# A change to a kernel

A Trainium2 kernel in raw Bass. Each change is traced through the code before it is run; then its result is given, and at the end why.

## The inputs

From the reference program:

~~~python
D_MODEL = 1024
BATCH = 1
SEQ = 1024
DEPTH = 1
CHUNK = 64
HEAD_DIM = 64
RWKV_WIDTH = D_MODEL // 2
RWKV_HEADS = RWKV_WIDTH // HEAD_DIM
ATTN_WIDTH = D_MODEL - RWKV_WIDTH
ATTN_HEADS = ATTN_WIDTH // HEAD_DIM
KV_HEADS = 2
GQA_GROUP = ATTN_HEADS // KV_HEADS
KV_WIDTH = KV_HEADS * HEAD_DIM
WINDOW = 128
WINDOW_CHUNKS = WINDOW // CHUNK
DECAY_LORA = 64
AAA_LORA = 64
GATE_LORA = 128
D_FF = -(-8 * D_MODEL // (3 * 256)) * 256
NORM_EPS = 1e-6
GN_EPS = 64e-5
L2_EPS = 1e-12
NEG_INF = -1e30
RWKV_IN_WIDTH = 3 * RWKV_WIDTH + DECAY_LORA + AAA_LORA + GATE_LORA
IN_WIDTH = RWKV_IN_WIDTH + ATTN_WIDTH + 2 * KV_WIDTH
kernel_name = "hybrid_rwkv7_swa_sink_alibi_block"
_drawn_inputs = setup_inputs
def setup_inputs(seed: int = 0) -> dict:
    key = jax.random.key(seed)
    ks = jax.random.split(key, 24)
    nrm = lambda k, shape, s: jax.random.normal(k, shape, jnp.float32) * s
    L = DEPTH
    return {
        "x": nrm(ks[0], (BATCH, SEQ, D_MODEL), 1.0),
        "norm_mix_g": 1.0 + nrm(ks[1], (L, D_MODEL), 0.02),
        "w_in": nrm(ks[2], (L, D_MODEL, IN_WIDTH), D_MODEL ** -0.5),
        "mu_shift": jax.random.uniform(ks[3], (L, RWKV_IN_WIDTH), jnp.float32),
        "w0": nrm(ks[4], (L, RWKV_WIDTH), 0.5),
        "w_up": nrm(ks[5], (L, DECAY_LORA, RWKV_WIDTH), DECAY_LORA ** -0.5),
        "a0": nrm(ks[6], (L, RWKV_WIDTH), 0.5),
        "a_up": nrm(ks[7], (L, AAA_LORA, RWKV_WIDTH), AAA_LORA ** -0.5),
        "g_up": nrm(ks[8], (L, GATE_LORA, RWKV_WIDTH), GATE_LORA ** -0.5),
        "k_k": 0.85 + nrm(ks[9], (L, RWKV_WIDTH), 0.05),
        "k_a": 1.0 + nrm(ks[10], (L, RWKV_WIDTH), 0.05),
        "r_k": nrm(ks[11], (L, RWKV_HEADS, HEAD_DIM), 0.1),
        "gn_g": 1.0 + nrm(ks[12], (L, RWKV_WIDTH), 0.02),
        "gn_b": nrm(ks[13], (L, RWKV_WIDTH), 0.02),
        "sinks": nrm(ks[14], (L, ATTN_HEADS), 1.0),
        "w_out": nrm(ks[15], (L, D_MODEL, D_MODEL), D_MODEL ** -0.5),
        "norm_ffn_g": 1.0 + nrm(ks[16], (L, D_MODEL), 0.02),
        "w_gate_up": nrm(ks[17], (L, D_MODEL, 2 * D_FF), D_MODEL ** -0.5),
        "w_down": nrm(ks[18], (L, D_FF, D_MODEL), D_FF ** -0.5),
        "norm_final_g": 1.0 + nrm(ks[19], (D_MODEL,), 0.02),
    }
def setup_inputs(seed=0):
    import zlib
    import numpy as np
    out = dict(_drawn_inputs(seed))
    spreads = {}
    factors = {'norm_mix_g': 3.053,
     'k_k': 36.311,
     'gn_g': 21.847,
     'gn_b': 21.98,
     'sinks': 25.272,
     'norm_ffn_g': 4.128,
     'norm_final_g': 8.056}
    for name, (base, spread) in spreads.items():
        noise = np.random.default_rng([zlib.crc32(name.encode()), seed]).standard_normal(out[name].shape)
        drawn = base * np.exp(spread * noise) if base else spread * noise
        out[name] = __import__('jax').numpy.asarray(drawn.astype(out[name].dtype))
    for name, factor in factors.items():
        out[name] = (out[name] * factor).astype(out[name].dtype)
    return out
~~~

## The kernel

This version passes the check below. Parts that the changes do not touch are left out, as marked.

~~~python
from contextlib import ExitStack
import numpy as np
import concourse.bass as bass
from concourse import mybir
ALU = mybir.AluOpType
ACT = mybir.ActivationFunctionType
AX_X = mybir.AxisListType.X
F32 = mybir.dt.float32
F32R = mybir.dt.float32r
U32 = mybir.dt.uint32
P = 128
T = 1024
D = 1024
NT = T // P
KD = D // P
HD = 64
H = 8
NP = H // 2
# ... lines 19 to 21 left out
NIN = NRW + NAT
FF = 2816
HALF = 512
# ... lines 25 to 27 left out
BAND = 192
DECAY = float(np.exp(-0.5))
# ... lines 30 to 32 left out
NEG = -1e30
LEVELS = [16, 32]
C_ID, C_CUM, C_UP, C_LID, C_LEV, C_BLK, C_ONE, C_PAIR, C_END = np.cumsum([0, P, P + 4, 2 * P, 2 * P, 2 * P, P, P, 4]).tolist()
R_MU, R_A0, R_KK, R_KA, R_RK, R_GG, R_GB, R_N1, R_N2, R_END = np.cumsum(
    [0, NRW, NP, NP, NP, NP, NP, NP, KD, KD]).tolist()
def constants():
# ... lines 39 to 52 left out
    c[:, C_PAIR:C_PAIR + 2] = s // HD == np.arange(2)[None, :]
    return c
def alibi():
    q, k = np.arange(P)[:, None], np.arange(BAND)[None, :] - HD
    seen = (k // HD <= q // HD) & (k // HD >= q // HD - 1)
# ... lines 58 to 64 stand in the diff
    root = ExitStack()
    def sem(name):
        return root.enter_context(nc.semaphore(name))
    BASE = (nc.sbuf_base + 31) // 32 * 32
    K = 1024
    def at(name, kb, shape, dt=F32):
        return nc.alloc_sbuf_tensor_at(name, shape, dt, offset=BASE + int(kb * K))
# ... lines 72 to 77 left out
    with root:
        bank = [root.enter_context(nc.psum_tensor(f"bank{b}", [P, HALF], F32)) for b in range(8)]
        full = [sem(f"bank_full{b}") for b in range(8)]
        free = [sem(f"bank_free{b}") for b in range(8)]
        class Jobs:
            base = [0] * 8
            def __init__(self, table, ahead=(), late=()):
                table = list(table) + list(ahead) + list(late)
                self.ahead, self.late = dict(ahead), dict(late)
                self.bank_of, self.nth, self.per = dict(table), {}, [0] * 8
                for job, b in table:
                    self.nth[job] = self.per[b]
                    self.per[b] += 1
                self.start = list(Jobs.base)
                for _, b in ahead:
                    self.start[b] += 1
            def end(self, tiles):
                self.last = tiles - 1
                for b in range(8):
                    Jobs.base[b] += self.per[b] * tiles
            def before(self, job, t):
                b = self.bank_of[job]
                n = self.start[b] + self.nth[job]
                if isinstance(t, int):
                    if t == -1 and job in self.ahead:
                        n += sum(other == b for other in self.late.values())
                    if t == self.last and job in self.late:
                        n -= sum(other == b for other in self.ahead.values())
                return t * self.per[b] + n
            def claim(self, pe, job, t):
                b = self.bank_of[job]
                pe.wait_ge(free[b], self.before(job, t))
                return bank[b]
            def done(self, mm, job):
                mm.then_inc(full[self.bank_of[job]], 1)
            def result(self, eng, job, t):
                b = self.bank_of[job]
                eng.wait_ge(full[b], self.before(job, t) + 1)
                return bank[b]
            def emptied(self, eng, job, t):
                eng.wait_ge(free[self.bank_of[job]], self.before(job, t) + 1)
            def read(self, ins, job):
                ins.then_inc(free[self.bank_of[job]], 1)
        class Order:
            def __init__(self, eng, name):
                self.eng, self.sem, self.n, self.turn, self.per = eng, sem(name), 0, 0, 0
            def __call__(self, ins):
                ins.then_inc(self.sem, 1)
                self.n += 1
                self.eng.wait_ge(self.sem, self.turn + self.n)
# ... lines 128 to 132 left out
            def leave(self, tiles):
                assert self.n == self.origin + self.per
                self.n, self.turn, self.per = self.origin + self.per * tiles, 0, 0
# ... lines 136 to 142 stand in the diff
        ones = cst[:, C_ONE:C_ONE + P]
        arv = at("arv", 8, [P, 16, T])
        rkv, kkn = arv[:, 0:12, :], arv[:, 12:16, :]
        rT, kT, vT = rkv[:, 0:4, :], rkv[:, 4:8, :], rkv[:, 8:12, :]
        hhi, hlo = at("hhi", 56, [P, KD, T], F32R), at("hlo", 88, [P, KD, T], F32R)
        wg = at("wg", 120, [P, 2, T])
# ... lines 149 to 159 left out
        ab = at("ab", 72, [P, NP, T])
        sq = at("sq", 180.5, [P, T])
        sgo = at("sgo", 180.5, [P, 2, W])
        w_upz = at("w_upz", 184.5, [P, W])
# ... lines 164 to 170 stand in the diff
        st8 = at("st8", 148.5, [P, 10, H])
        snk = at("snk", 151.75, [P, H])
        mix = at("mix", 152, [P, 8, T])
        prod = at("prod", 184, [P, 2, HALF])
        sb = [at("scores0", 88, [P, H, BAND]), at("scores1", 197, [P, H, BAND]), at("scores2", 102, [P, H, BAND])]
        rnx = at("rnx", 116, [P, 2, 4, 2, HD])
        sgt0, einv0, ecs0 = at("sgt0", 197, [P, W]), at("einv0", 149.5, [P, NP, P]), small[:, 44:48]
        gT = vT
        KB = at("KB", 88, [P, H, 2, P])
        NB = [at("NB0", 128, [P, H, 2, P]), at("NB1", 96, [P, H, 2, P])]
        Ts1, Ts2 = at("Ts1", 104, [P, H, P]), at("Ts2", 108, [P, H, P])
        X, XT = at("X", 112, [P, H, P]), at("XT", 116, [P, H, P])
        ein, einv = at("ein", 120, [P, NP, P + 1]), at("einv", 123, [P, NP, P])
        bt, kt_, rs_, us_ = (at(n, kb, [P, W]) for n, kb in (("bt", 126), ("kt", 136), ("rs", 138), ("us", 140)))
        S, Sn = at("S", 142, [P, NP, P]), at("Sn", 144, [P, NP, P])
        oc, osq, on = at("oc", 146, [P, H, HD]), at("osq", 148, [P, H, HD]), at("on", 150, [P, H, HD])
        sgt, vtk = at("sgt", 188, [P, W]), at("vtk", 190, [P, W])
        sm = at("sm", 192, [P, 4, H])
# ... lines 189 to 191 left out
        LA, LV, LM, LY = (at(n, kb, [64, w]) for n, kb, w in (("LA", 203, 320), ("LV", 204.25, 320), ("LM", 205.5, 512),
# ... lines 193 to 217 left out
        class Ring:
            def __init__(self, tag, kb):
# ... lines 220 to 223 left out
                self.landed = [sem(f"{tag}_landed{s}") for s in range(2)]
                self.hi_ready = sem(f"{tag}_hi")
                self.lo_ready = sem(f"{tag}_lo")
        class Layer:
# ... lines 228 to 235 left out
            def load(self, sp, s, turn, tile, rows=0, first=False):
                if not first:
                    sp.wait_ge(self.ring.lo_ready, 2 * turn + (2 * self.t0 + s - 1))
# ... lines 239 to 251 left out
            def split_lo(self, dve, s, turn):
                dve.wait_ge(self.ring.hi_ready, 2 * turn + (2 * self.t0 + s + 1))
                dve.tensor_tensor(self.ring.lo[:, s, 0:self.kt, :], self.ring.raw[:, s, 0:self.kt, :],
                                  self.ring.hi[:, s, 0:self.kt, :].bitcast(F32), ALU.subtract
                                  ).then_inc(self.ring.lo_ready, 1)
# ... lines 257 to 261 left out
            def half(self, pe, s, half, turn, ahi, alo, ready=None):
                pe.wait_ge(self.ring.lo_ready, 2 * turn + (2 * self.t0 + s + 1))
# ... lines 264 to 273 left out
            def some(self, pe, s, half, turn, ahi, alo, ks, low, high, ready):
                if low == 0:
                    pe.wait_ge(self.ring.lo_ready, 2 * turn + (2 * self.t0 + s + 1))
# ... lines 277 to 297 left out
        class Halves(Layer):
# ... lines 299 to 304 left out
            def products(self, pe, s, turn, ahi, alo, ready=None):
                pe.wait_ge(self.ring.lo_ready, 2 * turn + (2 * self.t0 + s + 1))
# ... lines 307 to 316 left out
        ring1, ring2 = Ring("ring1", RING1), Ring("ring2", RING2)
        def row(ap):
            return ap.rearrange("p a n -> p (a n)")
        s_cst, s_par = sem("s_cst"), sem("s_par")
        s_x = [sem(f"s_x{k}") for k in range(KD)]
        s_sqk, s_acc1, s_rms1, s_c0, s_dg, s_hh, s_hl = (
            sem(f"s1_{n}") for n in ("sqk", "acc", "rms", "c0", "dg", "hh", "hl"))
        s_w0h, s_w0l = sem("s1_w0h"), sem("s1_w0l")
# ... lines 325 to 328 left out
        IN = Layer(ring1, w_in, KD, NIN // 2 - 2, IN1)
        nsh = NRW // 2
        HEAD = 2
        def stage1_sync(sp):
            for k in range(KD):
                sp.dma_start(xin[:, k, :], x_t[:, k, :]).then_inc(s_x[k], 16)
                if k == 0:
                    sp.dma_start(par[:, :], par_in).then_inc(s_par, 16)
# ... lines 337 to 339 left out
        def stage1_scalar(act):
            def high(k):
                act.wait_ge(s_x[k], 16)
                act.activation(hhi[:, k, :], xin[:, k, :], ACT.Copy, scale=par[:, R_N1 + k:R_N1 + k + 1]).then_inc(s_hh, 1)
            def weights(s):
                act.wait_ge(ring1.landed[s], 16)
                act.activation(ring1.hi[:, s, 0:HEAD, :], ring1.raw[:, s, 0:HEAD, :], ACT.Copy).then_inc(s_w0h, 1)
            def rest(s):
                act.activation(ring1.hi[:, s, HEAD:KD, :], ring1.raw[:, s, HEAD:KD, :], ACT.Copy
                               ).then_inc(ring1.hi_ready, 1)
# ... lines 350 to 367 left out
            ins = act.activation(small[:, 8:16], b[:, 0:NT], ACT.Sqrt, bias=small[:, 32:33], scale=1.0 / D)
            JR.read(ins, "col")
        def stage1_tensor(pe):
# ... lines 371 to 381 left out
            for k in range(4):
                ready(k)
                for s in range(2):
                    if k == 0:
                        pe.wait_ge(s_w0l, s + 1)
                    if k == HEAD:
                        pe.wait_ge(ring1.lo_ready, s + 1)
# ... lines 389 to 410 left out
        def stage1_vector(dve):
            dve.memset(small[:, 32:33], EPS).then_inc(s_c0, 1)
            dve.wait_ge(s_par, 16)
            def low(k):
                dve.wait_ge(s_hh, k + 1)
                dve.scalar_tensor_tensor(hlo[:, k, :], xin[:, k, :], par[:, R_N1 + k:R_N1 + k + 1],
                                         hhi[:, k, :].bitcast(F32), ALU.mult, ALU.subtract).then_inc(s_hl, 1)
            def weights(s):
                dve.wait_ge(s_w0h, s + 1)
                dve.tensor_tensor(ring1.lo[:, s, 0:HEAD, :], ring1.raw[:, s, 0:HEAD, :],
                                  ring1.hi[:, s, 0:HEAD, :].bitcast(F32), ALU.subtract).then_inc(s_w0l, 1)
            def rest(s):
                dve.wait_ge(ring1.hi_ready, s + 1)
                dve.tensor_tensor(ring1.lo[:, s, HEAD:KD, :], ring1.raw[:, s, HEAD:KD, :],
                                  ring1.hi[:, s, HEAD:KD, :].bitcast(F32), ALU.subtract).then_inc(ring1.lo_ready, 1)
# ... lines 426 to 442 left out
            dve.reciprocal(small[:, 16:24], small[:, 8:16]).then_inc(s_rms1, 1)
            dve.wait_ge(s_rms1, 1)
            dve.wait_ge(s_cst, 16)
            for t in range(NT):
                dve.tensor_scalar(dg[:, t, :], ident, small[:, 16 + t:17 + t], None, ALU.mult).then_inc(s_dg, 1)
# ... lines 448 to 451 left out
        s_shift, s_att, s_z2, s_ks = sem("s_shift"), sem("s_att"), sem("s_z2"), sem("s_ks")
        s_wd, s_gd, s_ssp = sem("s_wd"), sem("s_gd"), sem("s_ssp")
        s_aup, s_wup, s_gup, s_sgo, s_vd = sem("s_aup"), sem("s_wup"), sem("s_gup"), sem("s_sgo"), sem("s_vd")
        s_sgd = [sem("s_sgd0"), sem("s_sgd1")]
        s_zd = sem("s_zd")
        s_rnx, s_tm, s_gm = sem("s4_rnx"), sem("s4_tm"), sem("s4_gm")
        s_sqr, s_nrm, s_root, s_rn, s_prod = (sem(f"s4_{n}") for n in ("sq", "nrm", "root", "rn", "prod"))
# ... lines 459 to 461 left out
        def stage2_sync(sp):
# ... lines 463 to 476 left out
            sp.dma_start(a_upz[HD:P, :], a_up[0]).then_inc(s_aup, 16)
            sp.wait_ge(s_shift, NRW + 1)
            sp.dma_start(w_upz[0:HD, :], w_up[0]).then_inc(s_wup, 16)
            sp.dma_start(w0b[:, :], w0.to_broadcast([P, W])).then_inc(s_wup, 16)
# ... lines 481 to 493 left out
        def stage2_gpsimd(pool):
# ... lines 495 to 497 left out
            pool.memset(a_upz[0:HD, :], 0.0).then_inc(s_z2, 1)
# ... lines 499 to 502 left out
        def stage2_scalar(act):
# ... lines 504 to 508 left out
            def squares(p):
                if p:
                    act.wait_ge(s_ssp, p)
                act.activation(sq[:, :], kT[:, p, :], ACT.Square, scale=par[:, R_KK + p:R_KK + p + 1]).then_inc(s_sqr, 1)
# ... lines 513 to 518 left out
            def decay(*tiles):
                for n in tiles:
                    VT.emptied(act, f"sg{n}", 0)
                    act.activation(sgo[:, n % 2, :], sgo[:, n % 2, :], ACT.Sigmoid).then_inc(s_sgo, 1)
            act.wait_ge(s_shift, NRW + 1)
            act.activation(wg[0:HD, 0, :], wg[0:HD, 0, :], ACT.Tanh).then_inc(s_wd, 1)
            act.activation(wg[:, 1, :], wg[:, 1, :], ACT.Sigmoid).then_inc(s_gd, 1)
# ... lines 526 to 545 left out
        def stage2_vector(dve):
            order = Order(dve, "shift_order")
# ... lines 548 to 568 left out
            for i, layer in enumerate((IN0, IN1)):
                order.tile(i, 2)
# ... lines 571 to 574 left out
            with dve.Fori(2, nsh - 1) as i:
                order.tile(i, 2)
# ... lines 577 to 601 left out
            def decay(*tiles):
                for n in tiles:
# ... lines 604 to 606 left out
                    VT.read(dve.tensor_tensor(sgo[:, n % 2, :], b[:, :], w0b[:, :], ALU.add), f"sg{n}")
            dve.wait_ge(s_wup, 32)
            IN.split_lo(dve, 0, nsh + 2)
            queries(0, nsh + 1)
            decay(0, 1)
            queries(1, nsh + 1)
            decay(2, 3)
# ... lines 614 to 620 stand in the diff
        def stage2_tensor(pe):
            with pe.Fori(2, nsh) as i:
                for s in range(2):
                    IN.products(pe, s, i, hhi, hlo)
            def values(*tiles):
                for n in tiles:
                    b = VT.claim(pe, f"v{n}", 0)
                    for p in range(NP):
                        mm = pe.transpose(b[:, p * P:(p + 1) * P], vT[:, p, n * P:(n + 1) * P], ident)
                    VT.done(mm, f"v{n}")
            def sums(p):
# ... lines 632 to 638 left out
                mm.then_inc(s_ssp, 1) if p < NP - 1 else VT.done(mm, "ss")
# ... lines 640 to 661 left out
                        pe.wait_ge(s_wup, 32)
                        pe.wait_ge(s_z2, 3)
                    decay(2 * n - 12, 2 * n - 11)
# ... lines 665 to 671 stand in the diff
            def __init__(self, order):
                self.at, count = {}, list(Jobs.base)
                for job, t, b in order:
                    self.at[job, t] = b, count[b]
                    count[b] += 1
                Jobs.base = count
            def claim(self, pe, job, t):
                b, n = self.at[job, t]
                pe.wait_ge(free[b], n)
                return bank[b]
            def done(self, mm, job, t):
                mm.then_inc(full[self.at[job, t][0]], 1)
            def result(self, eng, job, t):
                b, n = self.at[job, t]
                eng.wait_ge(full[b], n + 1)
                return bank[b]
            def bank(self, job, t):
                return bank[self.at[job, t][0]]
            def emptied(self, eng, job, t):
                b, n = self.at[job, t]
# ... lines 692 to 703 stand in the diff
        order3 += [("b0", 0, 2), ("b1", 0, 3), ("b2", 0, 2), ("b3", 0, 3)]
        A = Plan(order3)
        def straight(body):
            for t in range(-2, NT):
                body(t, t >= 0, -1 <= t < NT - 1, t + 2 < NT)
        def unit(n):
            return n % NP, slice(n // NP * HALF, (n // NP + 1) * HALF)
# ... lines 711 to 720 stand in the diff
                sp.dma_start(bass.AP(d_i.tensor, o + T * P, [[8, P], [1, 8]]), pt[:, 0, 0, 0, 0:8]).then_inc(s_zd, 16)
        def stage3_gpsimd(pool):
            IN.J.result(pool, "11", IN.n - 1)
            pool.memset(pt[:, :, :, :, :], 0.0).then_inc(s_z2, 1)
            pool.wait_ge(s_z2, 4)
            for t in range(NT):
                pool.wait_ge(s_rcp, t + 1)
                for h in range(4, H):
                    pool.tensor_scalar(sb[t % 3][:, h, :], sb[t % 3][:, h, :], st8[:, 5 + 4 * (t % 2), h:h + 1], None,
                                       ALU.mult).then_inc(s_pg, 1)
# ... lines 731 to 734 left out
        def stage3_tensor(pe):
            def scores(m, *gs):
                for g in gs:
                    b = [A.claim(pe, f"sc{2 * g + e}", m) for e in range(2)]
                    for i in range(2):
                        for e in range(2):
                            r = slice(HD * e, HD * e + HD)
                            mm = pe.matmul(b[e][:, i * BAND:(i + 1) * BAND], att[r, 2 * g + i, m * P:(m + 1) * P],
                                           kk2[r, g ^ e, m * P:m * P + BAND], start=i == 0, stop=i == 1,
                                           skip_group_check=True)
                            if i:
                                A.done(mm, f"sc{2 * g + e}", m)
            def gates(*ns):
                for n in ns:
                    b = B.claim(pe, f"a{n}", 0)
                    p, c = unit(n)
                    B.done(pe.matmul(b[:, :], a_upz[:, p * P:(p + 1) * P], wg[:, 0, c], start=True, stop=True), f"a{n}")
            pe.wait_ge(s_ks, 32)
# ... lines 753 to 764 stand in the diff
                n, m = t + 1, t + 2
                def transposes(p):
                    if not live:
# ... lines 768 to 770 left out
                    b = A.claim(pe, f"pt{p}", t)
                    for e in range(2):
                        h = 2 * p + e
                        pe.transpose(b[:, e * P:(e + 1) * P], sb[t % 3][:, h, 0:P], ident)
# ... lines 775 to 778 left out
                def values(p):
# ... lines 780 to 788 left out
                    mm.then_inc(s_pv, 1) if p < NP - 1 else A.done(mm, "pv", t)
                if t < -1:
                    return
                if prep:
                    pe.wait_ge(s_rnx, n + 1)
                    b = A.claim(pe, "rn", n)
                    for j in range(4):
                        mm = pe.transpose(b[:, j * P:(j + 1) * P], rnx[:, n % 2, j, :, :].rearrange("p a n -> p (a n)"),
                                          ident)
                    A.done(mm, "rn", n)
# ... lines 799 to 804 stand in the diff
                    pe.wait_ge(s_pn, t + 1)
                    transposes(0)
                if ahead:
# ... lines 808 to 817 left out
                if live:
                    A.claim(pe, "pv", t)
# ... lines 820 to 822 left out
                if t == NT - 3:
                    against(pe, "b", ab, 0, 0)
                transposes(3)
                values(2)
                values(3)
                if t == NT - 3:
# ... lines 829 to 838 stand in the diff
                act.activation(rnx[:, n % 2, :, :, :], v.unsqueeze(3).to_broadcast([P, 4, 2, HD]), ACT.Copy
                               ).then_inc(s_rnx, 1)
            def key_scale(n):
                p, c = unit(n)
# ... lines 843 to 853 stand in the diff
                n = t + 1
                def exps(*hs):
                    if not prep:
                        return
                    k = 2 + 4 * (n % 2)
                    for h in hs:
                        if h == 0:
                            act.wait_ge(s_mx, 2 * n + 2)
                            act.activation(st8[:, k + 2, :], st8[:, k, :], ACT.Exp).then_inc(s_pe, 1)
                        act.activation(sb[n % 3][:, h, :], sb[n % 3][:, h, :], ACT.Exp, bias=st8[:, k + 1, h:h + 1],
                                       accum_out=st8[:, k + 3, h:h + 1]).then_inc(s_pe, 1)
# ... lines 865 to 868 left out
                def copies(p):
# ... lines 870 to 875 left out
                    ins = act.activation(row(pt[0:HD, p % 2, 1, :, :]), b[0:HD, 2 * P:4 * P], ACT.Copy)
# ... lines 877 to 881 left out
                if live:
                    p, c = unit(t)
                    act.wait_ge(s_gm, t + 1)
                    A.read(act.activation(vT[:, p, c], bank[7][:, :], ACT.Copy, scale=par[:, R_GG + p:R_GG + p + 1]), "g", t)
                if n + 1 < NT:
# ... lines 887 to 894 stand in the diff
                copies(0)
                exps(4, 5)
                copies(1)
                exps(6, 7)
                copies(2)
# ... lines 900 to 907 left out
        def stage3_vector(dve):
            order = Order(dve, "prep_order")
# ... lines 910 to 917 stand in the diff
                if live:
                    k = 5 + 4 * (t % 2)
                    pr = sb[t % 3]
                    dve.wait_ge(s_pe, 9 * t + 9)
                    order(dve.tensor_tensor(st8[:, k, :], st8[:, k, :], st8[:, k - 1, :], ALU.add))
                    dve.reciprocal(st8[:, k, :], st8[:, k, :]).then_inc(s_rcp, 1)
                    dve.wait_ge(s_rcp, t + 1)
                    dve.tensor_tensor(pr[:, 0:4, :], pr[:, 0:4, :], st8[:, k, 0:4].unsqueeze(2).to_broadcast([P, 4, BAND]),
                                      ALU.mult).then_inc(s_pn, 1)
                if t == NT - 2:
                    masked(dve, "b", NB[0], 0, 2, 3)
                if prep:
                    b = A.result(dve, "rn", n)
                    A.read(dve.scalar_tensor_tensor(kkn[:, p, c], kT[:, p, c], par[:, R_KK + p:R_KK + p + 1], b[:, :],
                                                    ALU.mult, ALU.mult), "rn", n)
                    A.emptied(dve, "rn", n)
                    dve.wait_ge(s_tm, n + 1)
                    order(dve.tensor_tensor(kT[:, p, c], kT[:, p, c], tm[:, n % 2, :], ALU.mult))
                    if n >= 2:
                        A.result(dve, "bs", n - 2)
# ... lines 938 to 961 stand in the diff
                    b = A.result(dve, "g", n)
                    dve.scalar_tensor_tensor(mix[:, p, c], mix[:, p, c], par[:, R_GB + p:R_GB + p + 1], b[:, :],
# ... lines 964 to 969 stand in the diff
                    dve.wait_ge(s_z5, 2)
                    masked(dve, "b", NB[0], 0, 0, 1)
# ... lines 972 to 975 left out
        IMAGE = H * 8 * IMG
# ... lines 977 to 997 left out
        s_m, s_mlo, s_xr = sem("s_mhi"), sem("s_mlo"), sem("s_xr")
        MIX_ORDER = [4, 5, 6, 7, 0, 1, 2, 3]
        (s_z5, s_seen, s_mix, s_sgt, s_vtk, s_prep, s_fac, s_img, s_lane, s_inv16, s_img2, s_xt, s_S, s_oc, s_osq,
         s_var, s_rstd, s_on, s_r, s_rlow, s_u, s_ulow) = (
            sem(f"s5_{n}") for n in ("zero", "seen", "mix", "sg", "v", "prep", "fac", "image", "lane", "inv16", "image2",
# ... lines 1003 to 1020 left out
        def against(pe, kind, src, t, g):
            pe.wait_ge(s_prep, 4 * t + 4)
            b = [C.claim(pe, f"{kind}{2 * g + e}", t) for e in range(2)]
            for i in range(2):
                for e in range(2):
# ... lines 1026 to 1029 left out
                    if i:
                        C.done(mm, f"{kind}{2 * g + e}", t)
        def exponentials(act, t, *js):
            for j in js:
                b = C.result(act, f"cum{j}", t)
                if t:
                    act.wait_ge(s_prep, 4 * t)
                v = b[:, 0:2 * (P + 1)].rearrange("p (a n) -> p a n", a=2)
                c = slice(2 * j, 2 * j + 2)
                act.activation(ein[:, c, :], v[:, :, :], ACT.Exp, scale=-DECAY)
                act.activation(ecs[:, t, c] if t else ecs0[:, c], v[:, :, P], ACT.Exp, scale=-DECAY)
                if t:
                    act.activation(ems[:, t, c], v[:, :, 0], ACT.Exp, scale=DECAY)
                ins = act.activation((einv if t else einv0)[:, c, :], v[:, :, 1:P + 1], ACT.Exp, scale=DECAY)
                C.read(ins, f"cum{j}", t)
        def prepare(dve, t):
            c = tok(t)
# ... lines 1047 to 1053 stand in the diff
            dve.tensor_tensor(kT[:, :, c], kT[:, :, c], rising[:, :, :], ALU.mult).then_inc(s_prep, 1)
            if t:
                dve.tensor_tensor(facs[:, t, :], ecs[:, t - 1, :] if t > 1 else ecs0, ems[:, t, :], ALU.mult).then_inc(s_fac, 1)
        def mix_high(act, n):
            k = MIX_ORDER[n]
            act.activation(mhi[:, k, :], mix[:, k, :], ACT.Copy).then_inc(s_m, 1)
# ... lines 1060 to 1063 left out
        up = cst[:, C_UP:C_UP + 2 * P].bitcast(U32).unsqueeze(1).to_broadcast([P, 2, 2 * P])
        def masked(dve, kind, m, t, *gs):
            for g in gs:
                h0 = 4 * (g // 2) + g % 2
                b = C.result(dve, f"{kind}{g}", t)
                dve.sem_inc(s_seen, 1)
                ins = dve.copy_predicated(m[:, h0:h0 + 3:2, :, :].rearrange("p h a n -> p h (a n)"), up,
                                          b[:, :].rearrange("p (h n) -> p h n", h=2))
                C.read(ins, f"{kind}{g}", t)
        def stage5_sync(sp):
# ... lines 1074 to 1085 left out
            def scatter(t):
# ... lines 1087 to 1096 left out
                sp.dma_start(X[:, :, :], bass.AP(d_i.tensor, P, [[2 * P, P], [8 * IMG2, H], [1, P]])).then_inc(s_xl, 16)
                if t:
                    C.result(sp, "U", t - 1)
                sp.dma_start(XT[:, :, :], bass.AP(d_i.tensor, 0, [[2 * P, P], [8 * IMG2, H], [1, P]])).then_inc(s_xt, 16)
# ... lines 1101 to 1129 left out
        def stage5_gpsimd(pool):
            cleared(pool, 5, 8)
            pool.wait_ge(s_z5, 8)
            for t in range(NT):
                pool.wait_ge(s_var, t + 1)
                pool.sem_inc(s_seen, 1)
                pool.tensor_scalar(rstd, var, 1.0 / HD, GN_EPS, ALU.mult, ALU.add).then_inc(s_rstd, 1)
                pool.wait_ge(s_rstd, 2 * t + 1)
                pool.tensor_tensor(rstd, rstd, expo, ALU.pow).then_inc(s_rstd, 1)
        def stage5_tensor(pe):
# ... lines 1140 to 1149 left out
            def corners(n, t):
                for g in range(2):
                    b = C.claim(pe, f"t{n}{g}", t)
                    if n == 1:
                        pe.wait_ge(s_xl, 16 * t + 16)
# ... lines 1155 to 1270 left out
        def stage5_scalar(act):
# ... lines 1272 to 1282 left out
            for t in range(NT):
# ... lines 1284 to 1304 left out
                else:
                    C.emptied(act, "S", t)
                    act.wait_ge(s_fac, t + 1)
                    for p in range(NP):
                        ins = act.activation(S[:, p, :], Sn[:, p, :], ACT.Copy, scale=facs[:, t + 1, p:p + 1])
                    ins.then_inc(s_S, 1)
# ... lines 1311 to 1314 left out
        def stage5_vector(dve):
            order = Order(dve, "rec_order")
# ... lines 1317 to 1331 left out
            def lanes(t):
# ... lines 1333 to 1357 left out
                for w, count in ((4, 2), (8, 1)):
                    at_ = [(2 * w * (BLK + 1) * q, w ** 3 * q, w * w * q) for q in range(count)]
                    for o, cu, sq_ in at_:
                        ins = dve.tensor_tensor(cube(cu, w), left(block(LA, o + w, w), w),
# ... lines 1362 to 1365 left out
                    for o, cu, sq_ in at_:
                        ins = dve.tensor_tensor(cube(cu, w), left(block(LV, o, w), w), right(square(sq_, w), w), ALU.mult)
                    order(ins)
                    for o, cu, sq_ in at_:
                        ins = dve.tensor_reduce(block(LV, o + w, w), cube(cu, w), AX_X, ALU.add)
# ... lines 1371 to 1378 left out
            def outputs(t):
# ... lines 1380 to 1384 left out
                dve.tensor_tensor(mix[:, 0:NP, tok(t)], oc[:, :, :].rearrange("p (a b) n -> p a (b n)", a=NP),
                                  mix[:, 0:NP, tok(t)], ALU.add).then_inc(s_mix, 1)
# ... lines 1387 to 1396 left out
            for t in range(NT):
# ... lines 1398 to 1418 left out
                if not last:
# ... lines 1420 to 1422 left out
                    for e in range(2):
                        r = slice(HD * e, HD * e + HD)
                        ins = dve.tensor_tensor(Sn[r, :, r], b[r, :].rearrange("p (a n) -> p a n", a=NP)[:, :, r],
# ... lines 1426 to 1433 left out
                ins = dve.tensor_tensor(oc[:, :, :], o, mean.unsqueeze(2).to_broadcast([P, H, HD]), ALU.subtract)
# ... lines 1435 to 1440 left out
                dve.tensor_reduce(var, osq[:, :, :], AX_X, ALU.add).then_inc(s_var, 1)
# ... lines 1442 to 1446 left out
        s_x1, s_xsq, s_x1hi, s_x1lo, s_acc, s_dg2 = (sem(f"s6_{n}") for n in ("x1", "xsq", "x1hi", "x1lo", "acc", "diag"))
# ... lines 1448 to 1507 left out
        def stage6_scalar(act):
# ... lines 1509 to 1511 left out
            def scaled(k):
                act.wait_ge(s_xs[k], 16)
                act.wait_ge(s_x1lo, k + 1)
                act.activation(x1[:, k, :], x1[:, k, :], ACT.Copy, scale=par[:, R_N2 + k:R_N2 + k + 1]).then_inc(s_xscale, 1)
            for k in range(KD):
# ... lines 1517 to 1519 left out
                act.activation(x1hi[:, k, :], x1[:, k, :], ACT.Copy, scale=par[:, R_N2 + k:R_N2 + k + 1]).then_inc(s_x1hi, 1)
# ... lines 1521 to 1534 left out
        def stage6_vector(dve):
# ... lines 1536 to 1543 left out
            for k in range(KD):
# ... lines 1545 to 1557 left out
                dve.scalar_tensor_tensor(x1lo[:, k, :], x1[:, k, :], par[:, R_N2 + k:R_N2 + k + 1],
                                         x1hi[:, k, :].bitcast(F32), ALU.mult, ALU.subtract).then_inc(s_x1lo, 1)
# ... lines 1560 to 1569 left out
            for t in range(NT):
                dve.tensor_scalar(dg2[:, t, :], ident, rms2[:, t:t + 1], None, ALU.mult).then_inc(s_dg2, 1)
            block_sums(dve, 3, 4)
        s_gat, s_sil, s_hida, s_hidb, s_hh7, s_hl7 = (
            sem(f"s7_{n}") for n in ("gat", "sil", "hid_a", "hid_b", "hh", "hl"))
        s_spill = [sem("s7_spill0"), sem("s7_spill1")]
        s_xs, s_xscale = [sem(f"s7_x1spill{i}") for i in range(KD)], sem("s7_x1scaled")
# ... lines 1577 to 1816 left out
        def stage7_vector(dve):
# ... lines 1818 to 1820 left out
            def gate(f):
                for half, c in enumerate((lows, highs)):
                    b = GUC.J.result(dve, f"0{half}", f)
                    if f:
                        dve.wait_ge(s_sil, 2 * f - 1 + half)
                    GUC.J.read(dve.tensor_tensor(gat[half][:, :], b[:, :], rsb2[:, c], ALU.mult), f"0{half}")
                    GUC.J.emptied(dve, f"0{half}", f)
                    dve.sem_inc(s_gat, 1)
# ... lines 1829 to 1918 left out
            def add(layer, s, turn):
# ... lines 1920 to 1945 left out
        def stage7_tensor(pe):
# ... lines 1947 to 1949 left out
            early, late = slice(0, HALF), slice(HALF, T)
# ... lines 1951 to 2061 left out
        def stage8_vector(dve):
            def add(s, turn):
# ... lines 2064 to 2165 left out
~~~

## The check

Each version is built for the chip and then run in the instruction-level simulator with its race detector on. The run must end, and the outputs must be finite and agree with the reference within bounds. A version can fail by a data race, a semaphore race, a deadlock, NaN or inf, wrong values, a read of memory that it has not written, or a refusal by the build. The simulator fills memory that was never written with NaN and refuses most reads of bytes that still belong to an earlier tile.

## Change 1, to the kernel above

~~~diff
--- before.py
+++ after.py
@@ -58,7 +58,7 @@
     b = np.zeros((P, H * BAND), np.float32)
     for h in range(H):
         slope = np.float32(2.0 ** (-8.0 * (h + 1) / H))
-        b[:, h * BAND:(h + 1) * BAND] = np.where(seen, -slope * np.abs(q - k), NEG) * HD ** 0.5
+        b[:, h * BAND:(h + 1) * BAND] = np.where(seen, -slope * np.abs(q - k), NEG)
     return b
 def hybrid_block(nc, x_t, par_in, w_in, w0, w_up, a_up, g_up, sinks, w_out, w_gate_up, w_down, norm_final_g,
                  consts, bias_in, out):
@@ -136,7 +136,7 @@
         cst = at("cst", 0, [P, C_END])
         par = at("par", 7.0625, [P, R_END])
         small = at("small", 7.375, [P, 128])
-        omka = small[:, 40:40 + NP]
+        omka, half_ka, half_a0 = small[:, 40:40 + NP], small[:, 56:56 + NP], small[:, 60:60 + NP]
         rn = small[:, 64:128]
         ident = cst[:, C_ID:C_ID + P]
         ones_blk = cst[:, C_BLK:C_BLK + P]
@@ -164,7 +164,7 @@
         w0b = at("w0b", 186.5, [P, W])
         a_upz = at("a_upz", 205.5, [P, W])
         gup = at("gup", 94, [P, W])
-        bias = at("bias", 96, [P, H, BAND])
+        bias, bias0 = at("bias", 96, [P, H, BAND]), at("bias0", 152, [P, H, BAND])
         pt = at("pt", 108, [P, 2, 2, 2, P])
         tm = at("tm", 112, [P, 2, HALF])
         vo = at("vo", 149.5, [P, W])
@@ -614,7 +614,9 @@
             IN.split_lo(dve, 1, nsh + 2)
             decay(4, 5, 6, 7)
             queries(0, nsh + 2)
-            order(dve.tensor_scalar(omka, par[:, R_KA:R_KA + NP], -1.0, 1.0, ALU.mult, ALU.add))
+            order(dve.tensor_scalar(omka, par[:, R_KA:R_KA + NP], -0.5, 1.0, ALU.mult, ALU.add))
+            order(dve.tensor_scalar(half_ka, par[:, R_KA:R_KA + NP], 0.5, None, ALU.mult))
+            order(dve.tensor_scalar(half_a0, par[:, R_A0:R_A0 + NP], 0.5, None, ALU.mult))
             dve.wait_ge(s_root, 1)
             dve.reciprocal(rn, rn).then_inc(s_rn, 1)
             queries(1, nsh + 2)
@@ -665,7 +667,7 @@
             for turn in range(nsh, NIN // 2):
                 for s in range(2):
                     IN.products(pe, s, turn, hhi, hlo, after=lambda half: last_turns(turn, s, half))
-        s_bias, s_snk, s_xl = sem("s_bias"), sem("s_snk"), sem("s5_x")
+        s_bias, s_near, s_xl = sem("s_bias"), sem("s_bias_and_sinks"), sem("s5_x")
         s_mx, s_pe, s_pn, s_pv = (sem(f"s3_{n}") for n in ("mx", "exp", "norm", "pv"))
         s_rcp, s_pg = sem("s3_recip"), sem("s3_norm_low")
         class Plan:
@@ -692,12 +694,13 @@
                 eng.wait_ge(free[b], n + 1)
             def read(self, ins, job, t):
                 ins.then_inc(free[self.at[job, t][0]], 1)
-        B = Jobs([(f"a{n}", 4 + n % 4) for n in range(8)])
+        B = Jobs([(f"a{n}", 4 + n) for n in range(4)])
         B.end(1)
         order3 = [(f"sc{p}", 0, p) for p in range(NP)] + [("cum0", 0, 4), ("cum1", 0, 5)]
         for t in range(-1, NT):
             n = t + 1
             order3 += [("rn", n, 0)] if n < NT else []
+            order3 += [("late", n, 6)] if n < 4 else []
             order3 += [(f"sc{p}", n + 1, p) for p in range(NP)] if n + 1 < NT else []
             order3 += [("bs", n, 1), ("g", n, 7)] if n < NT else []
             order3 += [(f"pt{p}", t, 4 + p % 2) for p in range(NP)] + [("pv", t, 6)] if t >= 0 else []
@@ -711,10 +714,12 @@
         def stage3_sync(sp):
             sp.wait_ge(s_sgd[0], 16)
             sp.dma_start(sgt0[:, :], sg_dram[0:P, :]).then_inc(s_sgt, 16)
+            sp.wait_ge(ring1.lo_ready, 2 * ring1.turns)
+            sp.dma_start(bias0[:, :, :], bias_in.rearrange("p (h n) -> p h n", h=H)).then_inc(s_near, 16)
+            sp.dma_start(snk[:, :], sinks.to_broadcast([P, H])).then_inc(s_near, 16)
             IN.J.result(sp, "11", IN.n - 1)
+            sp.dma_start(gup[:, :], g_up[0]).then_inc(s_gup, 16)
             sp.dma_start(bias[:, :, :], bias_in.rearrange("p (h n) -> p h n", h=H)).then_inc(s_bias, 16)
-            sp.dma_start(gup[:, :], g_up[0]).then_inc(s_gup, 16)
-            sp.dma_start(snk[:, :], sinks.to_broadcast([P, H])).then_inc(s_snk, 16)
             sp.wait_ge(s_z2, 4)
             for o in (0, (T + 8) * P):
                 sp.dma_start(bass.AP(d_i.tensor, o, [[T, P], [1, T]]), pt.rearrange("p a b c n -> p (a b c n)")).then_inc(s_zd, 16)
@@ -753,12 +758,11 @@
             for half in range(2):
                 IN.J.emptied(pe, f"0{half}", IN.n - 1)
             scores(0, 0)
-            pe.wait_ge(s_aup, 16)
-            gates(0, 1, 2, 3)
             for half in range(2):
                 IN.J.emptied(pe, f"1{half}", IN.n - 1)
             scores(0, 1)
-            gates(4, 5, 6, 7)
+            pe.wait_ge(s_aup, 16)
+            gates(0, 1, 2, 3)
             pe.wait_ge(s_gup, 16)
             VT.emptied(pe, "vt2", 0)
             def body(t, live, prep, ahead):
@@ -799,6 +803,10 @@
                     b = A.claim(pe, "g", n)
                     A.done(pe.matmul(b[:, :], gup[:, unit(n)[0] * P:(unit(n)[0] + 1) * P], wg[:, 1, unit(n)[1]],
                                      start=True, stop=True), "g", n)
+                    if n < 4:
+                        b = A.claim(pe, "late", n)
+                        A.done(pe.matmul(b[:, :], a_upz[:, unit(n)[0] * P:(unit(n)[0] + 1) * P],
+                                         wg[:, 0, unit(n + NP)[1]], start=True, stop=True), "late", n)
                 if t == -1:
                     cumulative(pe, 0)
                 if live:
@@ -829,10 +837,9 @@
                     against(pe, "b", ab, 0, 1)
             straight(body)
         def stage3_scalar(act):
-            for n in range(8):
+            def gate(n, b):
                 p, c = unit(n)
-                b = B.result(act, f"a{n}", 0)
-                B.read(act.activation(ab[:, p, c], b[:, :], ACT.Sigmoid, bias=par[:, R_A0 + p:R_A0 + p + 1]), f"a{n}")
+                return act.activation(ab[:, p, c], b[:, :], ACT.Tanh, bias=half_a0[:, p:p + 1], scale=0.5)
             act.wait_ge(s_rn, 1)
             def spread(n):
                 v = rn.rearrange("p (t h) -> p t h", h=H)[:, 4 * (n // NP):4 * (n // NP) + 4, 2 * (n % NP):2 * (n % NP) + 2]
@@ -843,11 +850,14 @@
                 if n >= 2:
                     act.wait_ge(s_prod, n - 1)
                 act.activation(tm[:, n % 2, :], ab[:, p, c], ACT.Identity, bias=omka[:, p:p + 1],
-                               scale=par[:, R_KA + p:R_KA + p + 1]).then_inc(s_tm, 1)
+                               scale=half_ka[:, p:p + 1]).then_inc(s_tm, 1)
             for n in range(2):
                 act.wait_ge(s_sgd[n], 16 * NT // 2)
+            IN.J.result(act, "11", IN.n - 1)
             spread(0)
-            for n in range(8):
+            for n in range(4):
+                B.read(gate(n, B.result(act, f"a{n}", 0)), f"a{n}")
+            for n in range(4):
                 B.emptied(act, f"a{n}", 0)
             key_scale(0)
             def body(t, live, prep, ahead):
@@ -887,8 +897,12 @@
                     if n:
                         A.result(act, "rn", n - 1)
                     spread(n + 1)
+                    if n + 1 >= NP:
+                        A.emptied(act, "late", n + 1 - NP)
                     key_scale(n + 1)
                 exps(0, 1)
+                if n < 4:
+                    A.read(gate(n + NP, A.result(act, "late", n)), "late", n)
                 if t > 0:
                     mixed(t - 1)
                 exps(2, 3)
@@ -910,8 +924,7 @@
             IN.J.result(dve, "11", IN.n - 1)
             for n in range(2):
                 dve.wait_ge(s_sgd[n], 16 * NT // 2)
-            dve.wait_ge(s_bias, 16)
-            dve.wait_ge(s_snk, 16)
+            dve.wait_ge(s_near, 32)
             def body(t, live, prep, ahead):
                 n, m = t + 1, t + 2
                 p, c = unit(n)
@@ -938,24 +951,22 @@
                     dve.scalar_tensor_tensor(prod[:, n % 2, :], rT[:, p, c], par[:, R_RK + p:R_RK + p + 1], kT[:, p, c],
                                              ALU.mult, ALU.mult).then_inc(s_prod, 1)
                 if ahead:
-                    sc, k = sb[m % 3], 2 + 4 * (m % 2)
+                    sc, k, dist = sb[m % 3], 2 + 4 * (m % 2), bias0 if m < 2 else bias
+                    if m == 2:
+                        dve.wait_ge(s_bias, 16)
                     if m >= 3:
                         A.result(dve, f"pt{NP - 1}", m - 3)
-                    c0 = HD if m == 0 else 0
-                    if m == 0:
-                        dve.memset(sc[:, :, 0:HD], NEG)
                     for q in range(NP):
+                        h0 = 4 * (q // 2) + q % 2
                         b = A.result(dve, f"sc{q}", m)
-                        for i in range(2):
-                            h = 4 * (q // 2) + q % 2 + 2 * i
-                            ins = dve.tensor_tensor_reduce(sc[:, h, c0:BAND], b[:, i * BAND + c0:(i + 1) * BAND],
-                                                           bias[:, h, c0:BAND], HD ** -0.5, snk[:, h:h + 1], ALU.add, ALU.max,
-                                                           st8[:, 1, h:h + 1])
+                        ins = dve.scalar_tensor_tensor(sc[:, h0:h0 + 3:2, :],
+                                                       b[:, 0:2 * BAND].rearrange("p (a n) -> p a n", a=2), HD ** -0.5,
+                                                       dist[:, h0:h0 + 3:2, :], ALU.mult, ALU.add)
                         A.read(ins, f"sc{q}", m)
                 if t == NT - 4:
                     prepare(dve, 0)
                 if prep:
-                    order(dve.scalar_tensor_tensor(ab[:, p, c], kkn[:, p, c], -1.0, ab[:, p, c], ALU.mult, ALU.mult))
+                    order(dve.scalar_tensor_tensor(ab[:, p, c], ab[:, p, c], 1.0, kkn[:, p, c], ALU.add, ALU.mult))
                     b = A.result(dve, "bs", n)
                     A.read(dve.tensor_tensor(mix[:, p, c], b[:, :], vT[:, p, c], ALU.mult), "bs", n)
                     A.emptied(dve, "bs", n)
@@ -964,6 +975,10 @@
                                              ALU.add, ALU.mult).then_inc(s_gm, 1)
                 if ahead:
                     A.emptied(dve, f"sc{NP - 1}", m)
+                    if m == 0:
+                        order(dve.memset(sc[:, :, 0:HD], NEG))
+                    order(dve.tensor_reduce(st8[:, 0, :], sc[:, :, :], AX_X, ALU.max))
+                    order(dve.tensor_tensor(st8[:, 1, :], st8[:, 0, :], snk[:, :], ALU.max))
                     dve.tensor_tensor(st8[:, k, :], snk[:, :], st8[:, 1, :], ALU.subtract).then_inc(s_mx, 1)
                     dve.tensor_scalar(st8[:, k + 1, :], st8[:, 1, :], -1.0, None, ALU.mult).then_inc(s_mx, 1)
                 if t == NT - 3:
@@ -1047,7 +1062,7 @@
             C.emptied(dve, "cum0", t)
             C.emptied(dve, "cum1", t)
             rising = einv if t else einv0
-            dve.tensor_tensor(ab[:, :, c], ab[:, :, c], rising[:, :, :], ALU.mult).then_inc(s_prep, 1)
+            dve.scalar_tensor_tensor(ab[:, :, c], ab[:, :, c], -0.5, rising[:, :, :], ALU.mult, ALU.mult).then_inc(s_prep, 1)
             to_rho, to_alpha = (ar7[:, 0, :, :], ar7[:, 1, :, :]) if t == NT - 1 else (rT[:, :, c], kkn[:, :, c])
             dve.tensor_tensor(to_alpha, kkn[:, :, c], ein[:, :, 0:P], ALU.mult).then_inc(s_prep, 1)
             dve.tensor_tensor(to_rho, rT[:, :, c], ein[:, :, 1:P + 1], ALU.mult).then_inc(s_prep, 1)
~~~

### Trace

1. Hunks in order.
- `alibi`: the factor `HD ** 0.5` goes.
- `small`: new columns 56:60 (`half_ka`) and 60:64 (`half_a0`).
- `bias0` at 152 KiB, `[P, H, BAND]`, 6 KiB.
- Stage 2 vector: `omka` becomes 1 - ka/2; two more ordered `tensor_scalar` instructions.
- Semaphores: `s_snk` becomes `s_near`.
- `B`: four gate jobs on banks 4 to 7, not eight. `order3` gains `("late", n, 6)` for n < 4.
- Sync: a wait on `ring1.lo_ready`, early `bias0` and `snk` loads, then `gup`, then `bias`.
- PE: four early gates; four "late" gates in the body, bank 6.
- ACT: Tanh gates, a late gate in the body, an added wait for "late" before `key_scale`.
- DVE: one score instruction per bank, then a separate reduce, and changed `ab` arithmetic.
- `prepare`: the factor -0.5.

2. Gate arithmetic. The sigmoid is (1 + tanh(x/2))/2. `gate` computes `ACT.Tanh` with `bias=half_a0` and `scale=0.5`, which is tanh((z + a0)/2). The key factor was 1 - ka + ka·a. It is now (1 - ka/2) + (ka/2)·tanh, which is equal. The product -kkn·a becomes (tanh + 1)·kkn in the body times -0.5 in `prepare`. `against` waits for `s_prep` at 4t + 4, so it sees the final value. The values agree.

3. Are `half_a0` and `half_ka` written before ACT reads them? Both writes go through `order`, which waits for completion on DVE. They precede `dve.reciprocal(rn, rn).then_inc(s_rn, 1)`. ACT's `act.wait_ge(s_rn, 1)` precedes every `gate` and `key_scale`. That closes the order. The visible aliases of `small` are 8:24, 32, 40:48 and 64:128; 56:64 is clear of those, and other users may be in lines left out.

4. Scores. The old form was (b + 8·bias)/8 and the new one is b/8 + bias, so the alibi change matches. For q = 1, h0 = 1 and the heads are 1 and 3, as before. There is one PSUM input and one SBUF input, which the Trainium skill allows. At m = 0 columns 0:64 are now read too. `A.emptied(dve, "sc3", 0)` waits for the last write before `dve.memset(sc[:, :, 0:HD], NEG)`, and `order` separates the memset, reduce and max. What the pad of `kk2` holds is in lines left out.

5. Does `bias0` collide with `mix`? `bias0` spans 152 to 158 KiB; `mix` begins at 152, so `mix[:, 0, 0:512]` overlaps it. `bias0` is used for m = 0 (t = -2) and m = 1 (t = -1). The first visible `mix` write is DVE's "bs" product at t = -1, n = 0. It follows the m = 1 scores and an `order` on the `ab` product. At t = -1 the reads are over before the write. For m = 2, `dve.wait_ge(s_bias, 16)` guards the other copy. This closes for the visible accesses.

6. Sync's early loads. `s_near` gets 16 + 16 and DVE waits for 32, the full total. The wait `ring1.lo_ready >= 2 * ring1.turns` depends on the value of `ring1.turns` when the function is emitted. If further layers on ring1 had been added to it by then, it could not be met. The lines of `Ring` and `Layer` that would settle this are left out, so it stays open.

7. The early gates. Four jobs on banks 4 to 7 are each claimed once, done once, and read once by ACT. ACT loops `B.read(gate(...))` for n = 0 to 3, and then waits for each to be emptied. `Jobs.base` gains one per bank, and `Plan` starts from that list. The counts agree.

8. Bank 6 in `Plan`. Call its count after B and any earlier use N. `order3` for t = -1 adds late 0; t = 0 adds late 1, then pv 0; t = 1 adds late 2, then pv 1; t = 2 adds late 3, then pv 2. The positions are late 0 = N, late 1 = N+1, pv 0 = N+2, late 2 = N+3, pv 1 = N+4, late 3 = N+5.
PE's issue order agrees: the late gate follows "g", and `A.claim(pe, "pv", t)` comes after it. The sequence is consistent on PE.

9. Does the reader free bank 6 in that order? First trips:
- t = -1: PE claims late 0 at `free[6] >= N`. ACT reads it, free = N+1.
- t = 0: PE claims late 1 at N+1. ACT reads it after `exps(0, 1)`, free = N+2. PE claims pv 0 at N+2 and ends with `A.done(mm, "pv", 0)`.
- t = 1, n = 2: PE claims late 2 with `pe.wait_ge(free[6], N+3)`. That needs pv 0 to have been read.

10. Who reads pv 0? GpSimd cannot touch PSUM by the Trainium skill's PSUM page, nor can a DMA, so the reader is ACT or DVE. DVE's body is printed up to `masked(dve, "b", NB[0], 0, 0, 1)` and has no "pv" read. On ACT the printed body calls `mixed(t - 1)` under `if t > 0`, the one-tile-late drain of tile t - 1. Its definition is in lines left out. The call's index, its guard and the name (attention output going into `mix`) fit a read of "pv" for t - 1.

11. ACT's order at t = 1 is now:
`exps(0, 1)`, then `if n < 4: A.read(gate(n + NP, A.result(act, "late", n)), "late", n)` with n = 2, then `if t > 0: mixed(t - 1)`, which is `mixed(0)`.
`A.result(act, "late", 2)` waits for `full[6] >= N+4`. That increment comes from PE's late 2 matmul. PE's late 2 waits for `free[6] >= N+3`, which is the release of pv 0, and `mixed(0)` on ACT comes after the wait. ACT waits for PE and PE waits for ACT.

12. Could something else break the cycle? Both engines execute their waits in program order, so ACT cannot reach `mixed(0)` while it waits for late 2. Before the change bank 6 held only pv in the body, so pv 1's claim needed only `mixed(0)`, and ACT had no wait in front of it that depended on bank 6. The t = 0 trip escapes because `mixed` is not called and late 0 precedes late 1 directly. An escape would be a pv 0 release in an unseen line, as in ACT's t = 0 trip or at the tail of DVE's body. The call `mixed(t - 1)` speaks against that.

13. Remaining places. `A.emptied(act, "late", n + 1 - NP)` before `key_scale(n + 1)`: for n + 1 = 4 it needs late 0, long since read. For n + 1 = 7 it needs late 3, read at t = 2. In itself this wait closes. The gate write `ab[:, p, 512:1024]` precedes its use by `key_scale` on the same engine, with that wait between.

14. Weighing. The arithmetic, the `bias0` alias and the early gates hold on the printed lines. The circular wait on bank 6 at t = 1 is independent of timing, given that `mixed` drains "pv". The wait on `ring1.turns` is a second, open way to the same kind of failure. The forecast is a hang in the second live trip's first half, with PE at late 2 and ACT at its result.

Verdict before the run: it deadlocks (chance of passing: 7 in 100).

### Result

The version read memory that it had not written, or went out of bounds.

~~~text
RuntimeError: Attempt to read data for sbuf tensor wg_55 (id: 12) accessed memory that's potentially conflicting with
  - ein_95 (line 71, 
~~~

## Trying a fix

The message is cut, but it names a read of `wg` that meets `ein`. Both start at 120 KiB. `wg[:, 0, HALF:T]` covers bytes 2048 to 4095 of that slot. `ein` holds 4 * 129 floats, 2064 bytes, so its last 16 bytes lie on `wg[:, 0, 512:516]`. Change 1 moved four gate matmuls on this half into the body; PE issues `cumulative(pe, 0)` after late 0, so tile 0's exponentials can write `ein` while late 1 to 3 still need the half. Tile 0 needs storage off `wg`, as `einv0` already has. The last 129 columns of the likely attention rows of `mix` stay unused until `mixed(6)`, after `prepare(dve, 0)`. Step 11 also names a wait cycle on bank 6; draining the older pv before reading the late gate removes it.

~~~diff
--- before.py
+++ after.py
@@ -176,4 +176,5 @@
         rnx = at("rnx", 116, [P, 2, 4, 2, HD])
         sgt0, einv0, ecs0 = at("sgt0", 197, [P, W]), at("einv0", 149.5, [P, NP, P]), small[:, 44:48]
+        ein0 = mix[:, NP:2 * NP, T - P - 1:T]
         gT = vT
         KB = at("KB", 88, [P, H, 2, P])
@@ -902,8 +903,8 @@
                     key_scale(n + 1)
                 exps(0, 1)
+                if t > 0:
+                    mixed(t - 1)
                 if n < 4:
                     A.read(gate(n + NP, A.result(act, "late", n)), "late", n)
-                if t > 0:
-                    mixed(t - 1)
                 exps(2, 3)
                 copies(0)
@@ -1052,5 +1053,5 @@
                 v = b[:, 0:2 * (P + 1)].rearrange("p (a n) -> p a n", a=2)
                 c = slice(2 * j, 2 * j + 2)
-                act.activation(ein[:, c, :], v[:, :, :], ACT.Exp, scale=-DECAY)
+                act.activation((ein if t else ein0)[:, c, :], v[:, :, :], ACT.Exp, scale=-DECAY)
                 act.activation(ecs[:, t, c] if t else ecs0[:, c], v[:, :, P], ACT.Exp, scale=-DECAY)
                 if t:
@@ -1063,8 +1064,9 @@
             C.emptied(dve, "cum1", t)
             rising = einv if t else einv0
+            falling = ein if t else ein0
             dve.scalar_tensor_tensor(ab[:, :, c], ab[:, :, c], -0.5, rising[:, :, :], ALU.mult, ALU.mult).then_inc(s_prep, 1)
             to_rho, to_alpha = (ar7[:, 0, :, :], ar7[:, 1, :, :]) if t == NT - 1 else (rT[:, :, c], kkn[:, :, c])
-            dve.tensor_tensor(to_alpha, kkn[:, :, c], ein[:, :, 0:P], ALU.mult).then_inc(s_prep, 1)
-            dve.tensor_tensor(to_rho, rT[:, :, c], ein[:, :, 1:P + 1], ALU.mult).then_inc(s_prep, 1)
+            dve.tensor_tensor(to_alpha, kkn[:, :, c], falling[:, :, 0:P], ALU.mult).then_inc(s_prep, 1)
+            dve.tensor_tensor(to_rho, rT[:, :, c], falling[:, :, 1:P + 1], ALU.mult).then_inc(s_prep, 1)
             dve.tensor_tensor(kT[:, :, c], kT[:, :, c], rising[:, :, :], ALU.mult).then_inc(s_prep, 1)
             if t:
~~~

Tile 0 no longer writes over `wg`, and later tiles keep `ein`, whose slot is free by then. PE's `against` waits for `s_prep` at 4 before the pv products that `mixed(6)` needs, which closes the reuse of the `mix` columns. Bank 6 now drains in plan order. The risk is a left-out user of 168 to 184 KiB, or another write of `mix` rows 4 to 7; the printed waits cover `sgo` and ring1. A pass is more likely than not. Chance of passing: 72 in 100.

The patched version passed the check.

The run confirms that the patched version passes the check; it was not run on a chip. Moving tile 0's falling factors off `wg` cures the refused read and keeps all of change 1. The place inside `mix` rests on a guess at left-out lines, though the race detector found nothing there. Reading the late gate after `mixed(t - 1)` gives up its earlier place on ACT; no run tested that hunk alone, so the cycle of step 11 is not proven.

## Why change 1 failed

The deciding rule is the check's: most reads of bytes that now belong to another tensor are refused, and the late gate matmul's read of `wg` is one of them. In the first kernel `gates(4, 5, 6, 7)` ran before the body, so plane 0 of `wg` was dead when `ein` was written, and the overlap did no harm.

A chip would be harmed too: by these addresses the matmul would take exponentials as gate inputs for tokens 512 to 515.

The trace in hindsight. No step tested how long `wg` lives. Step 1 records the late gates as "in the body, bank 6" without naming their SBUF operand, step 13 checks only their waits and the `ab` output, and step 14 lists the arithmetic, the `bias0` alias and the early gates as holding and says nothing of `wg`. It was assumed that a matmul moved into the body still finds its input. The pair `einv0` and `einv` was a hint: tile 0 already had its own rising factors but not its own falling ones.

The run ended in a refused read, so the hang that step 14 and the verdict forecast was not the result, and the cycle of steps 9 to 12 was not reported. It rests on `mixed` releasing "pv", which is not printed. The patched version puts the late gate after `mixed(t - 1)`, so it lacks that order; whether the failing one would have hung was not run. The wait on `ring1.turns`, left open in step 6, remains in the patched version and is met.

To carry over. When a matmul is moved later in a kernel with hand-placed SBUF, compute the byte range of each operand it reads and compare it, to the last byte, with every tensor that any engine may write between the old and the new place.
